# A change to a kernel

A Trainium2 kernel in Tile. Each change is traced through the code before it is run; then its result is given, and at the end why.

## The inputs

From the reference program:

~~~python
D_MODEL = 1024
BATCH = 1
SEQ = 256
DEPTH = 2
CHUNK = 64
Q_BLOCK = 128
N_MIXERS = 3
EPS = 1e-6
RET_HEADS = 4
RET_DK = D_MODEL
RET_DV = 2 * D_MODEL
RET_HK = RET_DK // RET_HEADS
RET_HV = RET_DV // RET_HEADS
RET_IN = 2 * RET_DK + 2 * RET_DV
ROPE_BASE = 10000.0
FOX_HEADS = 16
FOX_HD = 64
FOX_W = FOX_HEADS * FOX_HD
FOX_IN = 4 * FOX_W + FOX_HEADS
FOX_FORGET_BIAS = 2.0
GLA_HEADS = 4
GLA_DK = D_MODEL // 2
GLA_DV = D_MODEL
GLA_HK = GLA_DK // GLA_HEADS
GLA_HV = GLA_DV // GLA_HEADS
GLA_RANK = 16
GLA_TAU = 16.0
GLA_IN = 2 * GLA_DK + 2 * GLA_DV + GLA_RANK
MAX_POS_OFFSET = 100000
DEPTH_2 = 1
ATTN_WIDTH = D_MODEL // 2
ATTN_HEADS = 8
ATTN_HEAD_DIM = ATTN_WIDTH // ATTN_HEADS
DILATED_PAIRS = ((128, 1), (512, 4), (2048, 16))
ATTN_BLOCK = 128
ROPE_THETA = 10000.0
HGRN_WIDTH = D_MODEL - ATTN_WIDTH
HGRN_EXPAND = 128
HGRN_HEADS = HGRN_WIDTH // HGRN_EXPAND
HGRN_CHUNK = 16
MIX_WIDTH = ATTN_WIDTH + HGRN_WIDTH
NORM_EPS = 1e-6
_drawn_inputs = setup_inputs
def setup_inputs(seed=0):
    out = dict(first_inputs(seed))
    for name, value in second_inputs(seed + 1).items():
        if name != "x":
            out[name + "_2"] = value
    return out
def setup_inputs(seed=0):
    import zlib
    import numpy as np
    out = dict(_drawn_inputs(seed))
    spreads = {}
    factors = {'norm_g': 4.666,
     'fox_b_f': 3.889,
     'fox_q_gain': 8.0,
     'fox_k_gain': 8.0,
     'final_g': 4.754,
     'norm1_w_2': 4.29,
     'hgrn_norm_w_2': 6.869,
     'norm2_w_2': 4.286,
     'final_norm_w_2': 2.716}
    for name, (base, spread) in spreads.items():
        noise = np.random.default_rng([zlib.crc32(name.encode()), seed]).standard_normal(out[name].shape)
        drawn = base * np.exp(spread * noise) if base else spread * noise
        out[name] = __import__('jax').numpy.asarray(drawn.astype(out[name].dtype))
    for name, factor in factors.items():
        out[name] = (out[name] * factor).astype(out[name].dtype)
    return out
~~~

## The kernel

This version passes the check below. Parts that the changes do not touch are left out, as marked.

~~~python
import math
from contextlib import ExitStack
import numpy as np
import concourse.bass as bass
import concourse.tile as tile
from concourse import mybir
F32 = mybir.dt.float32
F32R = mybir.dt.float32r
BF16 = mybir.dt.bfloat16
I32 = mybir.dt.int32
AF = mybir.ActivationFunctionType
ALU = mybir.AluOpType
AX = mybir.AxisListType
PSUM = bass.MemoryType.PSUM
# ... lines 15 to 22 stand in the diff
NCB = 1024 + 6 * 32
V_MB, V_NG, V_QG, V_KG, V_BF, V_LB = 0, 48, 64, 65, 66, 67
NV = 67 + 8
N_A1, N_AV, N_AO = 8, 16, 8
N_BQ, N_BO = 16, 4
N_CI, N_CO = 14, 4
N_DG, N_DO = 22, 11
# ... lines 30 to 33 left out
        self.raw, self.split = {}, {}
        self.loaded = self.half = self.live = 0
        self.pos = {e: n for n, e in enumerate(entries)}
    def load(self):
        if self.loaded >= len(self.entries):
            return
        n = self.loaded
        e = self.entries[n]
        t = self.k.raw.tile([128, 2048], F32, tag="raw", name=f"raw{n}")
        self.k.nc.sync.dma_start(t, self.k.T["wbig"][e[1]] if e[0] == "w" else self.k.T["modt"][e[1]])
        self.raw[n] = t
        self.loaded += 1
# ... lines 46 to 86 left out
class Kernel:
    def __init__(self, ctx, nc, tc, T, tap=None):
        self.nc, self.tc, self.T = nc, tc, T
        self.tap = tap or (lambda *a: None)
        p = lambda name, **kw: ctx.enter_context(tc.tile_pool(name=name, **kw))
# ... lines 92 to 102 stand in the diff
        return f"{s}{self.n}"
    def u(self, shape=(128, 1024), dt=F32, name="u"):
        return self.up.tile(list(shape), dt, tag="u", name=self.nm(name))
    def h(self, shape=(128, 512), dt=F32, name="h"):
        return self.hp.tile(list(shape), dt, tag="h", name=self.nm(name))
    def small(self, n, name="s", dt=F32):
        return self.sm.tile([128, n], dt, tag="small", name=self.nm(name))
    def bank(self, name="ps"):
        return self.pp.tile([128, 512], F32, tag="ps", name=self.nm(name))
    def mm(self, out, lhsT, rhs, start, stop=True):
        self.nc.tensor.matmul(out, lhsT, rhs, start=start, stop=stop, skip_group_check=True)
    def lo_on_pool(self, i, hf):
# ... lines 115 to 120 stand in the diff
    def advance(self, g):
        try:
            next(g)
            return True
        except StopIteration:
            if g in self.sides:
                self.sides.remove(g)
            return False
# ... lines 129 to 132 left out
    def join(self, *gs):
        for g in gs:
            while g in self.sides:
                self.advance(g)
    def drain(self):
        while self.sides:
            for g in list(self.sides):
                self.advance(g)
    def rstd(self, out, ssq, scale, n, eps=EPS):
        v = self.nc.vector
        x = self.small(n, "nx")
        t = self.small(n, "nt")
# ... lines 145 to 151 stand in the diff
    def sumsq(self, out, x):
        junk = self.u(name="sq")
        self.nc.scalar.activation(junk, x, AF.Square, accum_out=out)
# ... lines 155 to 159 left out
    def hT(self, kb, tok=None):
# ... lines 161 to 164 left out
        ps = self.bank("fm")
# ... lines 166 to 175 left out
    def gemm_tm(self, groups, consume, before1=None):
        for tok in range(2):
            if tok and before1:
                before1()
            for g, tiles in enumerate(groups):
                ps = self.bank("tm")
                for half, i in enumerate(tiles):
                    hi, lo = self.ws.get(i)
                    for j in range(4):
                        kb = half * 4 + j
                        s = slice(j * 512, j * 512 + 512)
                        self.mm3(ps, self.hT(kb, tok), (hi[:, s], lo[:, s]), kb == 0, kb == 7)
                        if j == 1:
                            self.tick()
                    if tok == 1:
# ... lines 191 to 217 stand in the diff
        junk = self.u(name="mj")
        self.nc.vector.tensor_tensor_reduce(
            junk, raw[:, hf * 1024:hf * 1024 + 1024], self.cact, 1.0, 0.0, ALU.mult, ALU.add,
# ... lines 221 to 229 left out
    def gate_row(self, layer):
        nc, m, b = self.nc, self.modc, layer * 24 + 16
# ... lines 232 to 248 stand in the diff
        return row
    def transpose_split(self, src, tok, out_hi, out_lo, nblk, affine=None, w0=0):
        nc = self.nc
        ts = slice(tok * 128, tok * 128 + 128)
        for c in range(0, nblk, 4):
# ... lines 254 to 261 left out
            else:
# ... lines 263 to 272 left out
                nc.scalar.copy(oh, f3)
                nc.vector.tensor_tensor(ol, f3, oh, ALU.subtract)
# ... lines 275 to 386 stand in the diff
        ca = C.tile([128, NCA], F32, name="ca")
        self.vec = C.tile([128, NV], F32, name="vec")
        self.modc = C.tile([128, 48], F32, name="modc")
# ... lines 390 to 427 stand in the diff
        def operand(j):
            self.ws.need_mod(j)
            nc.vector.tensor_tensor(m[:, j:j + 1], m[:, j:j + 1], vec[:, V_MB + j:V_MB + j + 1], ALU.add)
            nc.vector.tensor_tensor(m[:, 8 + j:9 + j], m[:, 8 + j:9 + j], vec[:, V_MB + 8 + j:V_MB + 9 + j], ALU.add)
            nc.vector.scalar_tensor_tensor(
                m[:, 8 + j:9 + j], m[:, 8 + j:9 + j], 1.0, vec[:, V_NG + j:V_NG + j + 1], op0=ALU.add, op1=ALU.mult
            )
            full = self.h((128, 256), name="af")
# ... lines 436 to 492 stand in the diff
                nc.vector.bn_aggr(mv[:, 2 * t:2 * t + 2], st[:, 6 * t:6 * t + 6])
            mv3 = mv.rearrange("p (t c) -> p t c", c=2)
            self.rstd(rs[:, 0:2], mv3[:, :, 1], 1.0, 2)
            nc.vector.scalar_tensor_tensor(rs[:, 2:4], mv3[:, :, 0], -1.0, rs[:, 0:2], op0=ALU.mult, op1=ALU.mult)
            sg = gt.pop(h)
# ... lines 498 to 510 stand in the diff
                    vt[h] = self.u((128, 2, 512), name="v")
                nc.scalar.copy(vt[h][:, tok, :], ps)
            return f
        def consume_g(h):
            def f(g, tok, ps):
                if tok == 0:
                    gt[h] = self.u((128, 2, 512), name="g")
                nc.scalar.activation(gt[h][:, tok, :], ps, AF.Silu)
            return f
        for kind, h in (("v", 0), ("v", 1), ("g", 0), ("v", 2), ("g", 1), ("v", 3), ("g", 2), ("g", 3)):
# ... lines 521 to 528 stand in the diff
        self.ws_gate(0)
        self.new_hT()
        def mod1():
            while not self.ws.passed(19):
                yield
# ... lines 534 to 540 stand in the diff
            yield
        yield from self.gate_row(layer)
    def oT_of(self, kb, tok):
# ... lines 544 to 546 left out
    def edge(self, gen):
        self.edges = {}
        def f(tok, acc):
            self.edges[tok] = self.spawn(gen(tok, acc))
            self.advance(self.edges[tok])
        return f
    def attn_pair(self, p, q, k, v_of, v_ready, table, cum, out_of):
        nc = self.nc
        sb = [self.bank("s") for _ in range(2)]
# ... lines 556 to 566 left out
        sm = self.u((128, 2, 384), name="sm")
        nm, den = self.small(4), self.small(4)
# ... lines 569 to 574 left out
        for e in range(2):
            for t, (w, c) in enumerate(((128, 0), (256, 128))):
                j = 2 * e + t
                nc.scalar.activation(
                    sm[:, e, c:c + w], sm[:, e, c:c + w], AF.Exp, bias=nm[:, j:j + 1], scale=-1.0,
                    accum_out=den[:, j:j + 1],
                )
        nc.vector.reciprocal(den, den)
# ... lines 583 to 591 stand in the diff
            for j in range(3):
# ... lines 593 to 599 stand in the diff
        for e in range(2):
            o = ps[64 * e:64 * e + 64, off:off + 256]
# ... lines 602 to 608 stand in the diff
        nc, vec = self.nc, self.vec
        i0 = N_A1 + N_AV + N_AO
        C = self.const
        qT = [self.u((128, 4, 256), name="qT") for _ in range(2)]
        kT = [self.u((128, 4, 256), name="kT") for _ in range(2)]
        qcol = C.tile([128, 1], F32, name="qcol")
        nc.vector.tensor_scalar(qcol, vec[:, V_QG:V_QG + 1], -0.125, None, op0=ALU.mult)
        self.cb = C.tile([128, NCB], F32, name="cb")
# ... lines 617 to 624 left out
        ones = C.tile([96, 256], F32, name="ones256")
        nc.gpsimd.memset(ones, 1.0)
        def norm(ps, tok, dst, gain):
# ... lines 628 to 634 left out
            for c in range(2):
                nc.vector.tensor_tensor(
                    n[:, c * 512:c * 512 + 512].rearrange("p (h d) -> p h d", d=64),
# ... lines 638 to 646 stand in the diff
                    nc.tensor.transpose(tp[:, j * 128:j * 128 + 128], n[:, (c * 4 + j) * 128:(c * 4 + j) * 128 + 128], self.ident)
                nc.scalar.activation(
# ... lines 649 to 667 stand in the diff
            self.mm3(fp[0:96, 0:256], (wfh[:, kb, :], wfl[:, kb, :]), self.hT(kb), kb == 0, kb == 7)
        cum = C.tile([96, 256], BF16, name="cum")
        flags = set()
        def forget():
# ... lines 672 to 684 left out
            nc.vector.tensor_tensor(b, b, p, ALU.subtract)
# ... lines 686 to 692 stand in the diff
        outb = {}
# ... lines 694 to 706 left out
        def gated(m, full):
# ... lines 708 to 712 left out
                nc.gpsimd.tensor_tensor(f3, f3, sg[m // 2][:, blk, :], ALU.mult)
                nc.scalar.copy(oh, f3)
                nc.vector.tensor_tensor(ol, f3, oh, ALU.subtract)
# ... lines 716 to 722 stand in the diff
                if tok == 1:
                    flags.add(("v", c))
# ... lines 725 to 728 left out
        for m in range(4):
            def consume_g(ps, m=m):
                nc.scalar.activation(sg[m // 2][:, (m % 2) * 2:(m % 2) * 2 + 2, :], ps.rearrange("p (b t) -> p b t", t=256), AF.Silu)
                flags.add(("g", m))
            self.gemm_fm(i0 + m, consume_g)
        i0 += 4
# ... lines 735 to 744 stand in the diff
        nc, vec = self.nc, self.vec
        i0 = N_A1 + N_AV + N_AO + N_BQ + N_BO
        C = self.const
        cb = self.cb
        qT, kT = [self.u((128, 4, 256), name="dq")], [self.u((128, 4, 256), name="dk")]
# ... lines 750 to 753 left out
        flags = set()
        def rope(ps, tok, dst, scale):
            cos = cb[:, C_COS + tok * 64:C_COS + tok * 64 + 64]
            sin = cb[:, C_SIN + tok * 64:C_SIN + tok * 64 + 64]
            t1, t2 = self.h(name="t1"), self.h(name="t2")
            v3 = lambda x: x.rearrange("p (h d) -> p h d", d=64)
            nc.vector.tensor_tensor(v3(t1), v3(ps), cos.unsqueeze(1).to_broadcast([128, 8, 64]), ALU.mult)
            for a in range(2):
                w, r = slice(32 * a, 32 * a + 32), slice(32 - 32 * a, 64 - 32 * a)
# ... lines 763 to 781 stand in the diff
        f, q = self.u(name="f"), self.u(name="q")
# ... lines 783 to 799 left out
        vt = [self.h(name="vt") for _ in range(2)]
        hn = self.load_row("hnw", 512)
        self.n2row = self.load_row("n2w")
        self.oT = [(self.u((128, 4, 256), F32R, "oh"), self.u((128, 4, 256), F32R, "ol")) for _ in range(2)]
        def recur():
            K, T = self.u(name="K"), f
# ... lines 806 to 812 left out
            def small_level(n, K, Q):
# ... lines 814 to 820 left out
                p3 = ps[:, 0:256].rearrange("p (h t) -> p h t", t=32)
                if n == 0:
                    nc.vector.tensor_tensor(acc, p3, m, ALU.mult)
                else:
# ... lines 825 to 830 stand in the diff
                if lv < 7:
# ... lines 832 to 864 left out
                else:
# ... lines 866 to 870 left out
                    nc.scalar.copy(ao, ps.rearrange("p (h t) -> p h t", t=128))
# ... lines 872 to 884 stand in the diff
                nc.scalar.activation(sq, ps[t], AF.Square)
                nc.vector.tensor_reduce(ss[:, 4 * t:4 * t + 4], sq.rearrange("p (h d) -> p h d", d=128), AX.X, ALU.add)
# ... lines 887 to 890 left out
            for t in range(2):
                nc.vector.tensor_tensor(
                    on[t].rearrange("p (h d) -> p h d", d=128), ps[t].rearrange("p (h d) -> p h d", d=128),
# ... lines 894 to 904 stand in the diff
            m = p // 2
# ... lines 906 to 908 left out
        def finish(p):
            m = p // 2
            outb[m][1] += 1
            if outb[m][1] == 2:
                ps = outb[m][0].rearrange("p (b t) -> p b t", t=256)
# ... lines 914 to 924 stand in the diff
                    nc.scalar.activation(dst[tok], ps, AF.Silu)
                    nc.gpsimd.tensor_tensor(dst[tok], dst[tok], hn, ALU.mult)
                else:
                    nc.scalar.copy(dst[tok], ps)
                if tok == 1:
                    flags.add(flag)
            return f
# ... lines 932 to 940 stand in the diff
        self.fnrow = self.load_row("fnw")
        mT = [(self.u((128, 4, 256), F32R, "mh"), self.u((128, 4, 256), F32R, "ml")) for _ in range(6)]
        self.oT = mT
        gate = {}
# ... lines 945 to 954 stand in the diff
                nc.scalar.activation(gate[tok], ps, AF.Silu)
# ... lines 956 to 960 left out
        for n in range(4, 22):
            def consume(ps, n=n):
                t = self.h((128, 256), name="sg")
                nc.scalar.activation(t, ps[:, 0:256], AF.Silu)
                nc.vector.tensor_tensor(t, t, ps[:, 256:512], ALU.mult)
                oh, ol = (x[:, n % 4, :] for x in mT[n // 4])
                nc.scalar.copy(oh, t)
                nc.vector.tensor_tensor(ol, t, oh, ALU.subtract)
# ... lines 969 to 975 stand in the diff
        k = Kernel(ctx, nc, tc, T, tap)
# ... lines 977 to 986 left out
        k.ws = Stream(k, entries)
# ... lines 988 to 1029 left out
    for layer in range(2):
        pairs = [(j, 8 + j) for j in range(8)] + [(16 + 2 * j, 17 + 2 * j) for j in range(4)]
# ... lines 1032 to 1036 left out
    vec = np.zeros((128, NV), np.float32)
# ... lines 1038 to 1045 left out
    return dict(wbig=wbig, modt=modt, wf=wf, vec=vec)
# ... lines 1047 to 1053 left out
    dm = np.zeros((128, 4, 384), np.float64)
# ... lines 1055 to 1059 left out
    cb = np.zeros((128, NCB), np.float64)
# ... lines 1061 to 1068 left out
    ang = (np.arange(256, dtype=np.float32)[:, None] * inv[None, :]).astype(np.float64)
    c, sn = np.cos(ang), np.sin(ang)
    for tok in range(2):
# ... lines 1072 to 1080 left out
    return dict(ca=ca, dmask=dm.reshape(128, 1536).astype(np.float32), cb=cb.astype(np.float32))
def kernel(**inputs):
# ... lines 1083 to 1087 left out
    arrays["c"] = np.ascontiguousarray(a["c"])
    arrays["pos"] = np.ascontiguousarray(a["positions"])
# ... lines 1090 to 1096 stand in the diff
    T["out"] = nc.dram_tensor("out", (256, 1024), F32, kind="ExternalOutput").ap()
# ... lines 1098 to 1102 left out
~~~

## The check

Each version is built for the chip and then run in the instruction-level simulator with its race detector on. The run must end, and the outputs must be finite and agree with the reference within bounds. A version can fail by a data race, a semaphore race, a deadlock, NaN or inf, wrong values, a read of memory that it has not written, or a refusal by the build. The simulator fills memory that was never written with NaN and refuses most reads of bytes that still belong to an earlier tile. Tile gives a tile its slot at its first write; tiles of one tag take their slots in the order in which the code first writes them, while other ready work may be reordered; a deadlock over slots is found when the kernel is built. The race detector takes semaphore waits and drains, with what follows from them, as order. Queue order serves between TensorE's matmuls and transposes, except in the row-tile case below; on another engine it does not order a compute instruction's write after an earlier compute instruction's read, whatever the distance. It also counts as data races, when nothing orders them, two engines on one PSUM bank and 32-partition quadrant, reads included; two matmuls from different row tiles of one tiling mode into one bank and quadrant; and two Pool instructions in which different Q7 cores both read or both write the same 16 partitions, the cores being counted from each operand's start partition. A wait on an engine's compute instruction covers its earlier compute instructions. Most reads of SBUF or PSUM bytes last written under another tensor's name are refused, padding included.

## Change 1, to the kernel above

~~~diff
--- before.py
+++ after.py
@@ -15,8 +15,13 @@
 EPS = 1e-6
 D = 1024
 BIG = 1e30
-HB = 4
-RB = 3
+HB = 5
+RB = 4
+HOLD = 4
+WAIT = dict(
+    edge=6, readout=4, readout_t=4, norm=5, rope=4, soft=4, tr=2, fin=2,
+    level=2, lvl_last=2, rstats=3, rout=3, first=3, gate=2,
+)
 C_ID, C_INV, C_SEL = 0, 128, 129
 NCA = 145
 C_CAUS, C_DIL, C_COS, C_SIN, C_HM = 0, 384, 768, 896, 1024
@@ -92,11 +97,12 @@
         self.raw = p("raw", bufs=RB)
         self.wsp = p("wsp", bufs=HB)
         self.const = p("const", bufs=1)
-        self.up = p("up", bufs=18)
-        self.hp = p("hp", bufs=9)
+        self.up = p("up", bufs=17)
+        self.hp = p("hp", bufs=8)
         self.sm = p("sm", bufs=6)
         self.pp = p("pp", bufs=8, space=PSUM)
         self.sides = []
+        self.flags = set()
         self.n = 0
     def nm(self, s):
         self.n += 1
@@ -115,6 +121,14 @@
         if i < N_A1:
             return hf == 1
         return hf == 1 and i % 2 == 0
+    def wait(self, key):
+        for _ in range(WAIT[key]):
+            yield
+    def until(self, cond):
+        while not cond():
+            assert self.sides
+            for g in list(self.sides):
+                self.advance(g)
     def spawn(self, g):
         self.sides.append(g)
         return g
@@ -145,7 +159,10 @@
         v.tensor_scalar(x, ssq, scale, eps, op0=ALU.mult, op1=ALU.add)
         v.tensor_scalar(out.bitcast(I32), x.bitcast(I32), -0.5, float(0x5F3759DF), op0=ALU.mult, op1=ALU.add)
         v.tensor_scalar(x, x, -0.5, None, op0=ALU.mult)
-        for _ in range(3):
+        for _ in range(3 if n == 1 else 0):
+            v.tensor_scalar(t, out, out, x, op0=ALU.mult, op1=ALU.mult)
+            v.tensor_scalar(out, t, 1.5, out, op0=ALU.add, op1=ALU.mult)
+        for _ in range(0 if n == 1 else 3):
             v.tensor_tensor(t, out, out, ALU.mult)
             v.tensor_tensor(t, t, x, ALU.mult)
             v.scalar_tensor_tensor(out, t, 1.5, out, op0=ALU.add, op1=ALU.mult)
@@ -191,27 +208,38 @@
                         self.ws.done(i)
                     self.tick()
                 consume(g, tok, ps)
-    def gemm_out(self, tiles, oT, hold, consume, kper=2):
+    def gemm_out(self, tiles, oT, hold, consume, ready=None, final=False):
         accs = [[self.bank("oa") for _ in range(2)] for _ in range(2)]
-        nk = len(tiles) * kper
-        def part(n, tok):
+        tiles = list(tiles)
+        nk = len(tiles) * 2
+        def part(n, tok, cols=(0, 1), done=True):
+            if ready:
+                self.until(lambda: ready(n))
             hi, lo = self.ws.get(tiles[n])
-            for c in range(2):
-                for j in range(kper):
-                    kb = n * kper + j
+            for c in cols:
+                for j in range(2):
+                    kb = n * 2 + j
                     s = slice(j * 1024 + c * 512, j * 1024 + c * 512 + 512)
                     self.mm3(accs[tok][c], oT(kb, tok), (hi[:, s], lo[:, s]), kb == 0, kb == nk - 1)
-                if c == 1 and (tok == 1):
+                if c == 1 and tok == 1:
                     self.ws.done(tiles[n])
                 self.tick()
         head = len(tiles) - hold
         for n in range(head):
             part(n, 0)
             part(n, 1)
-        for tok in range(2):
+        for n in range(head, len(tiles)):
+            part(n, 0)
+        consume(0, accs[0])
+        if final:
+            for c in range(2):
+                for n in range(head, len(tiles)):
+                    part(n, 1, (c,))
+                consume(1 + c, accs[1])
+        else:
             for n in range(head, len(tiles)):
-                part(n, tok)
-            consume(tok, accs[tok])
+                part(n, 1)
+            consume(1, accs[1])
     def mod_block(self, i, hf, raw):
         layer, r = divmod(i, 12)
         blk = (r + 8 * hf) if r < 8 else 16 + 2 * (r - 8) + hf
@@ -232,17 +260,15 @@
         nc.vector.tensor_tensor(m[:, b:b + 8], m[:, b:b + 8], self.vec[:, V_MB + b:V_MB + b + 8], ALU.add)
         row = self.u(name="gate")
         self.grow = row
+        yield from self.wait("gate")
         for c in range(2):
-            dg = self.h(name="dg")
+            ps = self.bank("gr")
             for j in range(4):
-                nc.vector.tensor_scalar(
-                    dg[:, j * 128:j * 128 + 128], self.ident, m[:, b + c * 4 + j:b + c * 4 + j + 1], None, op0=ALU.mult
-                )
-            yield
-            ps = self.bank("gr")
-            self.mm(ps, self.ones, dg, True)
+                g = m[:, b + c * 4 + j:b + c * 4 + j + 1]
+                self.mm(ps[:, j * 128:j * 128 + 128], g.to_broadcast([128, 128]), self.ident, True)
             nc.scalar.copy(row[:, c * 512:c * 512 + 512], ps)
             yield
+        self.flags.add(("gate", layer))
     def load_row(self, name, w=1024):
         row = self.u(name="row")[:, :w]
         self.nc.sync.dma_start(row, self.T[name].to_broadcast([128, w]))
@@ -275,112 +301,130 @@
     def new_hT(self):
         self.hhi = self.const.tile([128, 8, 256], F32R, tag="hhi", name=self.nm("hhi"))
         self.hlo = self.const.tile([128, 8, 256], F32R, tag="hlo", name=self.nm("hlo"))
+    def halves(self, f):
+        for c in range(2):
+            f(c, slice(c * 512, c * 512 + 512))
+    def sq_halves(self, x):
+        ss = self.small(2, "ss")
+        junk = self.u(name="sq")
+        self.halves(lambda c, s: self.nc.scalar.activation(junk[:, s], x[:, s], AF.Square, accum_out=ss[:, c:c + 1]))
+        return ss
+    def row_rstd(self, ss):
+        r, t = self.small(1, "r"), self.small(1, "t")
+        self.nc.vector.tensor_tensor(t, ss[:, 0:1], ss[:, 1:2], ALU.add)
+        self.rstd(r, t, 1.0 / D, 1)
+        return r
+    def residual(self, tok, acc, gate=None):
+        v = self.nc.vector
+        x = self.u(name="x")
+        old = self.x[tok]
+        def f(c, s):
+            if gate is None:
+                v.tensor_tensor(x[:, s], acc[c], old[:, s], ALU.add)
+            else:
+                v.tensor_tensor(x[:, s], acc[c], gate[:, s], ALU.mult)
+                v.tensor_tensor(x[:, s], x[:, s], old[:, s], ALU.add)
+        self.halves(f)
+        self.x[tok] = x
+        return x
     def edge_AB(self, tok, acc):
         nc = self.nc
-        x1 = self.u(name="x1")
-        for c in range(2):
-            nc.vector.tensor_tensor(x1[:, c * 512:c * 512 + 512], acc[c], self.grow[:, c * 512:c * 512 + 512], ALU.mult)
-        nc.vector.tensor_tensor(x1, x1, self.x[tok], ALU.add)
-        self.x[tok] = x1
-        ss, r = self.small(1), self.small(1)
-        self.sumsq(ss, x1)
-        self.rstd(r, ss, 1.0 / D, 1)
+        x1 = self.residual(tok, acc, self.grow)
+        r = self.row_rstd(self.sq_halves(x1))
         xh = self.u(name="xh")
-        nc.scalar.activation(xh, x1, AF.Copy, scale=r)
-        for _ in range(4):
-            yield
+        nc.vector.tensor_scalar(xh[:, 0:512], x1[:, 0:512], r, None, op0=ALU.mult)
+        nc.scalar.activation(xh[:, 512:1024], x1[:, 512:1024], AF.Copy, scale=r)
+        yield from self.wait("edge")
         self.transpose_split(xh, tok, self.hhi, self.hlo, 8, (self.modc[:, 32:40], self.modc[:, 24:32]))
-        yield
     def edge_BC(self, tok, acc):
-        nc = self.nc
-        z = self.u(name="x2")
-        for c in range(2):
-            nc.vector.tensor_tensor(z[:, c * 512:c * 512 + 512], acc[c], self.grow[:, c * 512:c * 512 + 512], ALU.mult)
-        nc.vector.tensor_tensor(z, z, self.x[tok], ALU.add)
-        ss, r = self.small(2), self.small(2)
-        self.sumsq(ss[:, 0:1], z)
+        nc, v = self.nc, self.nc.vector
+        z = self.residual(tok, acc, self.grow)
         zf = self.u(name="zf")
-        nc.vector.tensor_tensor(zf, z, self.fgrow, ALU.mult)
-        self.sumsq(ss[:, 1:2], zf)
-        self.rstd(r[:, 0:1], ss[:, 0:1], 1.0 / D, 1)
+        sa = self.sq_halves(z)
+        self.halves(lambda c, s: v.tensor_tensor(zf[:, s], z[:, s], self.fgrow[:, s], ALU.mult))
+        sb = self.sq_halves(zf)
+        r = self.row_rstd(sa)
+        t, t2 = self.small(1, "t"), self.small(1, "t")
+        v.tensor_tensor(t, sb[:, 0:1], sb[:, 1:2], ALU.add)
+        v.tensor_scalar(t2, r, r, t, op0=ALU.mult, op1=ALU.mult)
+        r3, r23 = self.small(1, "r"), self.small(1, "r")
+        self.rstd(r3, t2, 1.0 / D, 1)
+        v.tensor_tensor(r23, r, r3, ALU.mult)
+        um = self.u(name="um")
+        self.halves(lambda c, s: v.scalar_tensor_tensor(um[:, s], zf[:, s], r23, self.n1row[:, s], op0=ALU.mult, op1=ALU.mult))
         x3 = self.u(name="x3")
-        nc.scalar.activation(x3, zf, AF.Copy, scale=r[:, 0:1])
+        nc.scalar.activation(x3, zf, AF.Copy, scale=r)
         self.x[tok] = x3
-        s2 = self.small(1)
-        nc.vector.tensor_tensor(s2, r[:, 0:1], r[:, 0:1], ALU.mult)
-        nc.vector.tensor_tensor(s2, s2, ss[:, 1:2], ALU.mult)
-        self.rstd(r[:, 1:2], s2, 1.0 / D, 1)
+        yield from self.wait("edge")
+        self.transpose_split(um, tok, self.hhi, self.hlo, 8)
+    def edge_CD(self, tok, acc):
+        v = self.nc.vector
+        x4 = self.residual(tok, acc)
+        r = self.row_rstd(self.sq_halves(x4))
         um = self.u(name="um")
-        nc.vector.scalar_tensor_tensor(um, x3, r[:, 1:2], self.n1row, op0=ALU.mult, op1=ALU.mult)
-        for _ in range(5):
-            yield
+        self.halves(lambda c, s: v.scalar_tensor_tensor(um[:, s], x4[:, s], r, self.n2row[:, s], op0=ALU.mult, op1=ALU.mult))
+        yield from self.wait("edge")
         self.transpose_split(um, tok, self.hhi, self.hlo, 8)
-        yield
-    def edge_CD(self, tok, acc):
-        nc = self.nc
-        x4 = self.u(name="x4")
-        for c in range(2):
+    def edge_out(self, step, acc):
+        nc, v = self.nc, self.nc.vector
+        tok = min(step, 1)
+        if step < 2:
+            self.x5, self.z5, self.s5 = self.u(name="x5"), self.u(name="z5"), self.small(2, "ss")
+            self.sq5 = self.u(name="sq")
+        x5, z5, ss = self.x5, self.z5, self.s5
+        for c in ((0, 1), (0,), (1,))[step]:
             s = slice(c * 512, c * 512 + 512)
-            nc.vector.tensor_tensor(x4[:, s], acc[c], self.x[tok][:, s], ALU.add)
-        self.x[tok] = x4
-        ss, r = self.small(1), self.small(1)
-        self.sumsq(ss, x4)
-        self.rstd(r, ss, 1.0 / D, 1)
-        um = self.u(name="um")
-        nc.vector.scalar_tensor_tensor(um, x4, r, self.n2row, op0=ALU.mult, op1=ALU.mult)
-        for _ in range(4):
-            yield
-        self.transpose_split(um, tok, self.hhi, self.hlo, 8)
-        yield
-    def edge_out(self, tok, acc):
-        nc = self.nc
-        x5 = self.u(name="x5")
-        for c in range(2):
-            s = slice(c * 512, c * 512 + 512)
-            nc.vector.tensor_tensor(x5[:, s], acc[c], self.x[tok][:, s], ALU.add)
-        ss, r = self.small(1), self.small(1)
-        self.sumsq(ss, x5)
-        self.rstd(r, ss, 1.0 / D, 1)
-        o = self.u(name="o")
-        nc.vector.scalar_tensor_tensor(o, x5, r, self.fnrow, op0=ALU.mult, op1=ALU.mult)
-        nc.sync.dma_start(self.T["out"][tok * 128:tok * 128 + 128, :], o)
+            v.tensor_tensor(x5[:, s], acc[c], self.x[tok][:, s], ALU.add)
+            nc.scalar.activation(self.sq5[:, s], x5[:, s], AF.Square, accum_out=ss[:, c:c + 1])
+            v.tensor_tensor(z5[:, s], x5[:, s], self.fnrow[:, s], ALU.mult)
+        if step != 1:
+            r = self.row_rstd(ss)
+            rows = slice(tok * 128, tok * 128 + 128)
+            v.tensor_scalar(z5[:, 0:512], z5[:, 0:512], r, None, op0=ALU.mult)
+            nc.sync.dma_start(self.T["out"][rows, 0:512], z5[:, 0:512])
+            nc.scalar.activation(z5[:, 512:1024], z5[:, 512:1024], AF.Copy, scale=r)
+            nc.scalar.dma_start(self.T["out"][rows, 512:1024], z5[:, 512:1024])
         yield
     def rope_tables(self):
-        nc, g = self.nc, self.nc.vector
+        nc, g = self.nc, self.nc.gpsimd
         TWO_PI = 2 * math.pi
         RND = 1.5 * 2.0 ** 23
-        pi_ = self.h((128, 256), I32, "posi")
-        nc.sync.dma_start(pi_, self.T["pos"].to_broadcast([128, 256]))
-        ang, n, r = (self.h((128, 256), F32, "rt") for _ in range(3))
-        g.tensor_copy(n, pi_)
+        W = [128, 256]
+        ang, n, r, t = (self.h(W, F32, "rt") for _ in range(4))
+        g.tensor_copy(n, self.posi)
         g.tensor_scalar(ang, n, self.inv, None, op0=ALU.mult)
+        def less(o, x, p):
+            g.tensor_scalar(t, n, p, None, op0=ALU.mult)
+            g.tensor_tensor(o, x, t, ALU.subtract)
         A = TWO_PI * 4096
         parts = [25600.0, 134.0, 1.921875]
         parts.append(float(np.float32(A - sum(parts))))
         g.tensor_scalar(n, ang, 1.0 / A, RND, op0=ALU.mult, op1=ALU.add)
         g.tensor_scalar(n, n, -RND, None, op0=ALU.add)
         for p in parts:
-            g.scalar_tensor_tensor(ang, n, -p, ang, op0=ALU.mult, op1=ALU.add)
+            less(ang, ang, p)
         B = [6.28125, 0.00193500518798828125]
         B.append(float(np.float32(TWO_PI - sum(B))))
+        PI = float(np.nextafter(np.float32(math.pi), np.float32(0)))
         out = []
         for shift in (0.0, 0.25):
-            t = self.const.tile([128, 256], F32, name=self.nm("trig"))
+            o = self.const.tile(W, F32, name=self.nm("trig"))
             g.tensor_scalar(n, ang, 1.0 / TWO_PI, shift, op0=ALU.mult, op1=ALU.add)
             g.tensor_scalar(n, n, RND, None, op0=ALU.add)
             g.tensor_scalar(n, n, -RND, None, op0=ALU.add)
-            g.scalar_tensor_tensor(r, n, -B[0], ang, op0=ALU.mult, op1=ALU.add)
-            g.scalar_tensor_tensor(r, n, -B[1], r, op0=ALU.mult, op1=ALU.add)
-            g.scalar_tensor_tensor(r, n, -B[2], r, op0=ALU.mult, op1=ALU.add)
-            PI = float(np.nextafter(np.float32(math.pi), np.float32(0)))
-            if shift:
-                g.tensor_scalar(r, r, math.pi / 2, PI, op0=ALU.add, op1=ALU.min)
-                g.tensor_scalar(r, r, -PI, None, op0=ALU.max)
-            else:
-                g.tensor_scalar(r, r, PI, -PI, op0=ALU.min, op1=ALU.max)
-            nc.scalar.activation(t, r, AF.Sin)
-            out.append(t)
-        self.sin, self.cos = out
+            less(r, ang, B[0])
+            less(r, r, B[1])
+            less(r, r, B[2])
+            g.tensor_scalar(r, r, math.pi / 2 if shift else 0.0, PI, op0=ALU.add, op1=ALU.min)
+            g.tensor_scalar(r, r, -PI, None, op0=ALU.max)
+            out.append((o, r if shift else None))
+            if not shift:
+                r0 = r
+                r = self.h(W, F32, "rt")
+        yield
+        self.sin, self.cos = out[0][0], out[1][0]
+        nc.scalar.activation(self.sin, r0, AF.Sin)
+        nc.scalar.activation(self.cos, r, AF.Sin)
     def stage_A(self):
         nc, T = self.nc, self.T
         C = self.const
@@ -390,38 +434,39 @@
         self.ones = C.tile([128, 128], F32, name="ones")
         self.x = [self.u(name="x0"), self.u(name="x1")]
         cb = self.u(name="cb")
+        self.posi = self.h((128, 256), I32, "posi")
+        for t in range(2):
+            nc.sync.dma_start(self.x[t], T["x"][t * 128:t * 128 + 128, :])
         nc.sync.dma_start(ca, T["ca"])
+        nc.sync.dma_start(cb, T["c"].to_broadcast([128, 1024]))
+        nc.sync.dma_start(self.vec, T["vec"])
         self.ident, self.inv = ca[:, C_ID:C_ID + 128], ca[:, C_INV:C_INV + 1]
         self.ca = ca
-        self.rope_tables()
-        nc.sync.dma_start(cb, T["c"].to_broadcast([128, 1024]))
-        nc.sync.dma_start(self.vec, T["vec"])
+        self.ws.load()
+        nc.sync.dma_start(self.posi, T["pos"].to_broadcast([128, 256]))
+        for _ in range(RB - 1):
+            self.ws.load()
+        trig = self.rope_tables()
+        self.advance(trig)
+        v = nc.vector
+        xT = [self.u((128, 4, 256), name="xT") for _ in range(2)]
+        ss, r = self.small(2), [self.small(1), self.small(1)]
+        junk = [self.u(name="sq") for _ in range(2)]
+        nc.scalar.activation(junk[0], self.x[0], AF.Square, accum_out=ss[:, 0:1])
+        v.tensor_tensor_reduce(junk[1], self.x[1], self.x[1], 1.0, 0.0, ALU.mult, ALU.add, ss[:, 1:2])
         for t in range(2):
-            nc.sync.dma_start(self.x[t], T["x"][t * 128:t * 128 + 128, :])
-        nc.vector.memset(self.ones, 1.0)
-        for _ in range(RB):
-            self.ws.load()
+            self.rstd(r[t], ss[:, t:t + 1], 1.0 / D, 1)
+        xh = [self.u(name="xh") for _ in range(2)]
+        nc.scalar.activation(xh[0], self.x[0], AF.Copy, scale=r[0])
+        v.tensor_scalar(xh[1], self.x[1], r[1], None, op0=ALU.mult)
         self.cact = self.u(name="cact")
         nc.scalar.activation(self.cact, cb, AF.Silu)
-        dm = [None] * 4
-        xT = [self.u((128, 4, 256), name="xT") for _ in range(2)]
-        ss, r = self.small(2), self.small(2)
         for t in range(2):
-            self.sumsq(ss[:, t:t + 1], self.x[t])
-        self.rstd(r, ss, 1.0 / D, 2)
-        for t in range(2):
-            xh = self.u(name="xh")
-            nc.scalar.activation(xh, self.x[t], AF.Copy, scale=r[:, t:t + 1])
             for c in range(2):
                 ps = self.bank("tx")
                 for j in range(4):
-                    nc.tensor.transpose(ps[:, j * 128:j * 128 + 128], xh[:, (c * 4 + j) * 128:(c * 4 + j) * 128 + 128], self.ident)
-                o = xT[c][:, :, t * 128:t * 128 + 128]
-                p3 = ps.rearrange("p (b t) -> p b t", t=128)
-                if c:
-                    nc.scalar.copy(o, p3)
-                else:
-                    nc.vector.tensor_copy(o, p3)
+                    nc.tensor.transpose(ps[:, j * 128:j * 128 + 128], xh[t][:, (c * 4 + j) * 128:(c * 4 + j) * 128 + 128], self.ident)
+                nc.scalar.copy(xT[c][:, :, t * 128:t * 128 + 128], ps.rearrange("p (b t) -> p b t", t=128))
         self.new_hT()
         m, vec = self.modc, self.vec
         acc = [self.bank("qk") for _ in range(8)]
@@ -436,57 +481,64 @@
             nc.vector.tensor_scalar(full, xT[j // 4][:, j % 4, :], m[:, 8 + j:9 + j], m[:, j:j + 1], op0=ALU.mult, op1=ALU.add)
             nc.scalar.copy(self.hhi[:, j, :], full)
             nc.vector.tensor_tensor(self.hlo[:, j, :], full, self.hhi[:, j, :], ALU.subtract)
+        dm = [self.u((128, 2, 384), name="dm") for _ in range(2)]
         for j in range(8):
             operand(j)
             hi, lo = self.ws.get(j)
-            if j == 6:
-                for h in range(4):
-                    dm[h] = self.h((128, 384), name="dm")
-                    nc.sync.dma_start(dm[h], T["dmask"][:, h * 384:h * 384 + 384])
+            if j == 2:
+                self.advance(trig)
+            if j == 7:
+                for h in range(2):
+                    nc.sync.dma_start(dm[h], T["dmask"][:, h * 768:h * 768 + 768].rearrange("p (a t) -> p a t", a=2))
             for b in range(16):
                 s = slice(b * 128, b * 128 + 128)
                 self.mm3(acc[b // 2][:, (b % 2) * 256:(b % 2) * 256 + 256], (hi[:, s], lo[:, s]), self.hT(j), j == 0 and b % 2 == 0, j == 7)
             self.ws.done(j)
-        qk = [None] * 8
-        def rope(b):
-            raw = self.h(name="qkr")
-            nc.scalar.copy(raw, acc[b])
-            o = self.u((128, 2, 256), name="qk")
-            x1, x2 = raw[:, 0:256], raw[:, 256:512]
-            e = nc.vector if b % 4 else nc.gpsimd
-            t1, t2 = self.h(name="r1"), self.h(name="r2")
-            r3 = raw.rearrange("p (a t) -> p a t", t=256)
-            e.tensor_tensor(t1.rearrange("p (a t) -> p a t", t=256), r3, self.cos.unsqueeze(1).to_broadcast([128, 2, 256]), ALU.mult)
-            e.tensor_tensor(t2.rearrange("p (a t) -> p a t", t=256), r3, self.sin.unsqueeze(1).to_broadcast([128, 2, 256]), ALU.mult)
-            e.tensor_tensor(o[:, 0, :], t1[:, 0:256], t2[:, 256:512], ALU.subtract)
-            e.tensor_tensor(o[:, 1, :], t1[:, 256:512], t2[:, 0:256], ALU.add)
-            qk[b] = o
+        raw = [self.u((128, 4, 256), name="qkr") for _ in range(4)]
+        for h in range(4):
+            for e in range(2):
+                nc.scalar.copy(raw[h][:, 2 * e:2 * e + 2, :], acc[4 * e + h].rearrange("p (a t) -> p a t", t=256))
+        qk = [None] * 4
         def ropes():
-            for b in (0, 4, 1, 5, 2, 6, 3, 7):
-                rope(b)
+            for h in range(4):
+                o = self.u((128, 4, 256), name="qk")
+                t1, t2 = self.u((128, 4, 256), name="r1"), self.u((128, 4, 256), name="r2")
+                v.tensor_tensor(t1, raw[h], self.cos.unsqueeze(1).to_broadcast([128, 4, 256]), ALU.mult)
+                v.tensor_tensor(t2, raw[h], self.sin.unsqueeze(1).to_broadcast([128, 4, 256]), ALU.mult)
+                half = lambda x: x.rearrange("p (e a) t -> p e a t", a=2)
+                v.tensor_tensor(half(o)[:, :, 0], half(t1)[:, :, 0], half(t2)[:, :, 1], ALU.subtract)
+                v.tensor_tensor(half(o)[:, :, 1], half(t1)[:, :, 1], half(t2)[:, :, 0], ALU.add)
+                qk[h] = o
                 yield
-        g_rope = self.spawn(ropes())
-        for _ in range(4):
-            self.advance(g_rope)
+                yield
+        self.spawn(ropes())
         vt, gt, P = {}, {}, {}
         self.oT = [(self.u((128, 4, 256), F32R, "oh"), self.u((128, 4, 256), F32R, "ol")) for _ in range(4)]
         def scores(h):
-            q, k = qk[h], qk[4 + h]
+            while qk[h] is None:
+                yield
+            yield
+            yield
+            q, k = qk[h][:, 0:2], qk[h][:, 2:4]
             ps = self.bank("sc")
             self.mm(ps[:, 0:256], k[:, 0, 0:128], q[:, 0, :], True)
             self.mm(ps[:, 0:256], k[:, 1, 0:128], q[:, 1, :], False)
             self.mm(ps[:, 256:384], k[:, 0, 128:256], q[:, 0, 128:256], False)
             self.mm(ps[:, 256:384], k[:, 1, 128:256], q[:, 1, 128:256], False)
             p = self.h((128, 384), name="P")
-            nc.vector.tensor_tensor(p, ps[:, 0:384], dm[h], ALU.mult)
+            nc.vector.tensor_tensor(p, ps[:, 0:384], dm[h // 2][:, h % 2, :], ALU.mult)
             P[h] = p
             yield
+        ready = set()
         def readout(h):
+            while h not in P:
+                yield
+            yield from self.wait("readout")
             o = [self.bank("pv") for _ in range(2)]
-            p, v = P.pop(h), vt.pop(h)
-            self.mm(o[0], p[:, 0:128], v[:, 0, :], True)
-            self.mm(o[1], p[:, 128:256], v[:, 0, :], True)
-            self.mm(o[1], p[:, 256:384], v[:, 1, :], False)
+            p, vh = P.pop(h), vt.pop(h)
+            self.mm(o[0], p[:, 0:128], vh[:, 0, :], True)
+            self.mm(o[1], p[:, 128:256], vh[:, 0, :], True)
+            self.mm(o[1], p[:, 256:384], vh[:, 1, :], False)
             st, mv, rs = self.small(12), self.small(4), self.small(4)
             for t in range(2):
                 nc.vector.bn_stats(st[:, 6 * t:6 * t + 6], o[t])
@@ -498,13 +550,13 @@
             on = self.u((128, 2, 512), name="on")
             for t in range(2):
                 nc.scalar.activation(on[:, t, :], o[t], AF.Identity, bias=rs[:, 2 + t:3 + t], scale=rs[:, t:t + 1])
-                nc.gpsimd.tensor_tensor(on[:, t, :], on[:, t, :], sg[:, t, :], ALU.mult)
-            yield
-            yield
-            yield
+                v.tensor_tensor(on[:, t, :], on[:, t, :], sg[:, t, :], ALU.mult)
+            yield from self.wait("readout_t")
             for t in range(2):
                 self.transpose_split(on[:, t, :], t, self.oT[h][0], self.oT[h][1], 4)
-            yield
+                if t == 0:
+                    yield
+            ready.add(h)
         def consume_v(h):
             def f(g, tok, ps):
                 if tok == 0:
@@ -521,8 +573,6 @@
             i = N_A1 + 2 * self.order_A.index((kind, h))
             self.gemm_tm([(i, i + 1)], (consume_v if kind == "v" else consume_g)(h))
             if kind == "v":
-                if h == 0:
-                    self.join(g_rope)
                 self.spawn(scores(h))
             else:
                 self.spawn(readout(h))
@@ -534,7 +584,7 @@
             self.mod_finish(1)
         self.spawn(mod1())
         i0 = N_A1 + N_AV
-        self.gemm_out(range(i0, i0 + N_AO), self.oT_of, 3, self.edge(self.edge_AB))
+        self.gemm_out(range(i0, i0 + N_AO), self.oT_of, HOLD, self.edge(self.edge_AB), lambda n: n // 2 in ready)
     order_A = [("v", 0), ("v", 1), ("g", 0), ("v", 2), ("g", 1), ("v", 3), ("g", 2), ("g", 3)]
     def gate_setup(self, layer):
         while not self.ws.passed(layer * 12 + 11):
@@ -583,9 +633,8 @@
         for e in range(2):
             for t, (w, c) in enumerate(((128, 0), (256, 128))):
                 j = 2 * e + t
-                nc.gpsimd.tensor_scalar(sm[:, e, c:c + w], sm[:, e, c:c + w], den[:, j:j + 1], None, op0=ALU.mult)
-        yield
-        yield
+                nc.vector.tensor_scalar(sm[:, e, c:c + w], sm[:, e, c:c + w], den[:, j:j + 1], None, op0=ALU.mult)
+        yield from self.wait("soft")
         pt = self.u((128, 2, 384), name="pt")
         pb = [self.bank("pt") for _ in range(2)]
         for e in range(2):
@@ -593,7 +642,7 @@
                 nc.tensor.transpose(pb[e][:, j * 128:j * 128 + 128], sm[:, e, j * 128:j * 128 + 128], self.ident)
         nc.scalar.copy(pt[:, 0, :], pb[0][:, 0:384])
         nc.vector.tensor_copy(pt[:, 1, :], pb[1][:, 0:384])
-        yield
+        yield from self.wait("tr")
         while not v_ready(p):
             yield
         ps, off, finish = out_of(p)
@@ -602,7 +651,10 @@
             self.mm(o, v_of(0, 2 * p + e), pt[:, e, 0:256], True, False)
             self.mm(o[:, 128:256], v_of(1, 2 * p + e), pt[:, e, 256:384], False)
         yield from finish(p)
-    def lane(self, pairs, *a):
+        yield
+    def lane(self, pairs, start, *a):
+        while not start():
+            yield
         for p in pairs:
             yield from self.attn_pair(p, *a)
     def stage_B(self):
@@ -638,9 +690,7 @@
                     ps[c].rearrange("p (h d) -> p h d", d=64),
                     r[:, c * 8:c * 8 + 8].unsqueeze(2).to_broadcast([128, 8, 64]), ALU.mult,
                 )
-            yield
-            yield
-            yield
+            yield from self.wait("norm")
             for c in range(2):
                 tp = self.bank("tq")
                 for j in range(4):
@@ -649,19 +699,17 @@
                     dst[c][:, :, tok * 128:tok * 128 + 128], tp.rearrange("p (b t) -> p b t", t=128), AF.Copy, scale=gain
                 )
                 yield
-        norms = []
+            normed.append(1)
+        normed = []
         def consume_qk(dst, gain):
             hold = {}
             def f(g, tok, ps):
                 hold[g] = ps
                 if g == 1:
-                    norms.append(self.spawn(norm([hold[0], hold[1]], tok, dst, gain)))
-                    self.advance(norms[-1])
+                    self.advance(self.spawn(norm([hold[0], hold[1]], tok, dst, gain)))
             return f
         self.join(self.edges[0])
         self.gemm_tm([(i0, i0 + 1), (i0 + 2, i0 + 3)], consume_qk(qT, qcol), lambda: self.join(self.edges[1]))
-        i0 += 4
-        self.gemm_tm([(i0, i0 + 1), (i0 + 2, i0 + 3)], consume_qk(kT, vec[:, V_KG:V_KG + 1]))
         i0 += 4
         fp = self.bank("f")
         for kb in range(8):
@@ -686,7 +734,8 @@
             nc.vector.tensor_copy(cum[64:96], b[64:96])
             yield
         self.advance(forget())
-        self.join(*norms)
+        self.gemm_tm([(i0, i0 + 1), (i0 + 2, i0 + 3)], consume_qk(kT, vec[:, V_KG:V_KG + 1]))
+        i0 += 4
         vt = [self.u(name="v") for _ in range(2)]
         sg = [self.u((128, 4, 256), name="sg") for _ in range(2)]
         self.oT = [(self.u((128, 4, 256), F32R, "oh"), self.u((128, 4, 256), F32R, "ol")) for _ in range(2)]
@@ -716,7 +765,7 @@
                 flags.add(("o", m))
         args = (qT, kT, lambda tok, h: vt[tok][:, h * 64:h * 64 + 64], lambda p: ("v", p // 4) in flags,
                 self.cb[:, C_CAUS:C_CAUS + 384], cum, out_of)
-        lanes = [self.spawn(self.lane(range(j, 8, 2), *args)) for j in range(2)]
+        lanes = [self.spawn(self.lane(range(j, 8, 2), lambda: len(normed) == 4, *args)) for j in range(2)]
         def consume_v(c):
             def f(g, tok, ps):
                 nc.scalar.copy(vt[tok][:, c * 512:c * 512 + 512], ps)
@@ -735,10 +784,11 @@
         self.ws_gate(1)
         self.fgrow = self.load_row("fgain")
         self.n1row = self.load_row("n1w")
-        self.join(*lanes)
-        self.drain()
         self.new_hT()
-        self.gemm_out(range(i0, i0 + N_BO), self.oT_of, 3, self.edge(self.edge_BC))
+        self.gemm_out(
+            range(i0, i0 + N_BO), self.oT_of, HOLD, self.edge(self.edge_BC),
+            lambda n: ("o", n) in flags and (n < N_BO - 1 or ("gate", 1) in self.flags),
+        )
     def ws_gate(self, layer):
         self.g_gate = self.spawn(self.gate_setup(layer))
     def stage_C(self):
@@ -763,19 +813,16 @@
                 nc.vector.tensor_tensor(
                     v3(t2)[:, :, w], v3(ps)[:, :, r], sin[:, w].unsqueeze(1).to_broadcast([128, 8, 32]), ALU.mult
                 )
-            nc.gpsimd.tensor_tensor(t1, t1, t2, ALU.add)
-            yield
-            yield
-            yield
+            nc.vector.tensor_tensor(t1, t1, t2, ALU.add)
+            yield from self.wait("rope")
             tp = self.bank("tq")
             for j in range(4):
                 nc.tensor.transpose(tp[:, j * 128:j * 128 + 128], t1[:, j * 128:j * 128 + 128], self.ident)
             nc.scalar.activation(dst[0][:, :, tok * 128:tok * 128 + 128], tp.rearrange("p (b t) -> p b t", t=128), AF.Copy, scale=scale)
-            yield
-        ropes = []
+            roped.append(1)
+        roped = []
         def consume_qk(g, tok, ps):
-            ropes.append(self.spawn(rope(ps, tok, (qT, kT)[g], (-0.125, 1.0)[g])))
-            self.advance(ropes[-1])
+            self.advance(self.spawn(rope(ps, tok, (qT, kT)[g], (-0.125, 1.0)[g])))
         self.join(self.edges[0])
         self.gemm_tm([(i0, i0 + 1), (i0 + 2, i0 + 3)], consume_qk, lambda: self.join(self.edges[1]))
         i0 += 4
@@ -825,6 +872,7 @@
                     tmp = self.h((128, 8, 32), name="mk")
                     nc.vector.tensor_tensor(tmp, p3, m, ALU.mult)
                     nc.gpsimd.tensor_tensor(acc, acc, tmp, ALU.add)
+            yield from self.wait("level")
             yield from small_level(0, K, q)
             for lv in range(8):
                 w = 1 << lv
@@ -872,13 +920,13 @@
                 K, Q, T = Kn, Qn, Tn
             while "i" not in flags:
                 yield
+            yield from self.wait("rstats")
             ps = [self.bank("ho") for _ in range(2)]
             for hd in range(4):
                 c = slice(hd * 128, hd * 128 + 128)
                 self.mm(ps[0][:, c], ad[:, 2 * hd, :], it[0][:, c], True)
                 self.mm(ps[1][:, c], ao[:, hd, :], it[0][:, c], True, False)
                 self.mm(ps[1][:, c], ad[:, 2 * hd + 1, :], it[1][:, c], False)
-            yield
             ss, r = self.small(8), self.small(8)
             for t in range(2):
                 sq = self.h(name="sq")
@@ -894,11 +942,10 @@
                     r[:, 4 * t:4 * t + 4].unsqueeze(2).to_broadcast([128, 4, 128]), ALU.mult,
                 )
                 nc.vector.tensor_tensor(on[t], on[t], gw[t], ALU.mult)
-            yield
-            yield
+            yield from self.wait("rout")
             for t in range(2):
                 self.transpose_split(on[t], t, self.oT[1][0], self.oT[1][1], 4)
-            yield
+            flags.add("rec")
         rec = self.spawn(recur())
         outb = {}
         def out_of(p):
@@ -914,11 +961,12 @@
                 oh, ol = (x[:, 2 * m:2 * m + 2, :] for x in self.oT[0])
                 nc.scalar.copy(oh, ps)
                 nc.vector.tensor_tensor(ol, ps, oh, ALU.subtract)
-                yield
-        self.join(*ropes)
+                flags.add(("o", 2 * m))
+                flags.add(("o", 2 * m + 1))
+            yield
         args = (qT, kT, lambda tok, h: vt[tok][:, h * 64:h * 64 + 64], lambda p: "v" in flags,
                 cb[:, C_DIL:C_DIL + 384], None, out_of)
-        lane = self.spawn(self.lane(range(4), *args))
+        lane = self.spawn(self.lane(range(4), lambda: len(roped) == 4, *args))
         def consume(dst, flag, gate=False):
             def f(g, tok, ps):
                 if gate:
@@ -932,9 +980,11 @@
         for c in (consume(vt, "v"), consume(it, "i"), consume(gw, "g", True)):
             self.gemm_tm([(i0, i0 + 1)], c)
             i0 += 2
-        self.join(lane, rec)
         self.new_hT()
-        self.gemm_out(range(i0, i0 + N_CO), self.oT_of, 3, self.edge(self.edge_CD))
+        self.gemm_out(
+            range(i0, i0 + N_CO), self.oT_of, HOLD, self.edge(self.edge_CD),
+            lambda n: ("o", n) in flags if n < 2 else "rec" in flags,
+        )
     def stage_D(self):
         nc = self.nc
         i0 = NT - N_DG - N_DO
@@ -945,10 +995,8 @@
         def first(tok, ps):
             full = self.h(name="mf")
             nc.vector.tensor_tensor(full, gate.pop(tok), ps, ALU.mult)
-            yield
-            yield
+            yield from self.wait("first")
             self.transpose_split(full, tok, mT[0][0], mT[0][1], 4)
-            yield
         def consume0(g, tok, ps):
             if g == 0:
                 gate[tok] = self.h(name="sg")
@@ -969,7 +1017,7 @@
             self.gemm_fm(i0, consume)
             i0 += 1
         self.join(*list(self.sides))
-        self.gemm_out(range(i0, i0 + N_DO), self.oT_of, 3, self.edge(self.edge_out))
+        self.gemm_out(range(i0, i0 + N_DO), self.oT_of, HOLD, self.edge(self.edge_out), final=True)
         self.drain()
 def build(nc, tc, T, tap=None):
     with ExitStack() as ctx:
@@ -1090,7 +1138,7 @@
     for name, src in (("fgain", a["final_g"]), ("n1w", a["norm1_w_2"]), ("n2w", a["norm2_w_2"]),
                       ("hnw", a["hgrn_norm_w_2"]), ("fnw", a["final_norm_w_2"])):
         arrays[name] = np.ascontiguousarray(src.reshape(1, -1))
-    nc = bacc.Bacc("TRN2", target_bir_lowering=False, num_devices=1)
+    nc = bacc.Bacc("TRN2", target_bir_lowering=False, num_devices=1, dynamic_dma_scratch_size=1024)
     T = {
         n: nc.dram_tensor(n, v.shape, mybir.dt.from_np(v.dtype), kind="ExternalInput").ap() for n, v in arrays.items()
     }
~~~

### Trace

1. Hunks in order.
- HB 4→5, RB 3→4, HOLD=4, WAIT table.
- `up` 18→17, `hp` 9→8; `self.flags`, `wait` and `until` added.
- `rstd` gets a pointer-scalar form for n == 1.
- `gemm_out` gets `ready`, `final` and a new tail order (four "oa" banks, oT tiles).
- `gate_row` uses a broadcast matmul, and the `ones` memset goes.
- Edges are rewritten by halves (tags u and small).
- `rope_tables` moves to Pool (tag h).
- Stage A loads are reordered; raw and dm become u tiles; readout sets `ready`.
- Attention gets new waits, a Vector multiply and a `start` gate.
- Stage B does k after forget, and its joins go.
- Stage C sets `("o", ..)` and `"rec"` flags, and its joins go.
- Stage D uses `final=True`. DMA scratch becomes 1024.

2. Space. raw grows 8 KiB, up shrinks 4 and hp shrinks 2. The wsp tile sizes are in lines left out, so no total can be formed. The scratch carveout shrinks in exchange. Nothing here is decided by the printed lines.

3. `rstd`, n == 1: `v.tensor_scalar(t, out, out, x, ...)` computes out·out·x, then (t+1.5)·out. Both pointer scalars are fp32 [128,1], and the Trainium skill (DVE scalar operands) requires only that two pointer scalars share a dtype. Legal, and the same value as before.

4. `gate_row`: lhsT is g broadcast over 128 columns and rhs is the identity, so out[m,n] = g[n], as wanted. Each of four matmuls has start True in one bank. The skill's PSUM page says that `first_mm` clears bits, not data, and nothing accumulates here, so earlier columns survive. The printed reader of `self.ones` is gone with the memset; unseen lines may read it, and that is not guessed.

5. `rope_tables` on Pool: SBUF operands only, all starting at partition 0. h tiles are posi, n, ang, t, r and a second r: six of eight. The Sin calls come at j == 2, before the copies and ropes that need them. The products n·25600 (n ≤ 4) and n·6.28125 (n below about 4096) are exact in fp32. Closed.

6. Stage A layout: `raw[h][:, 2e:2e+2]` takes `acc[4e+h]`, so q lies in 0:2 and k in 2:4. `scores` slices the same way. dm[h // 2][:, h % 2] matches the 768-column load. u tiles at the raw copies: x 2, cact 1, dm 2, raw 4, nine of 17. `gemm_out` there waits for `n // 2 in ready`: part n reads kb 2n and 2n+1, inside oT[n//2], which `readout(n//2)` has filled. Agrees.

7. Edges. In BC, x3 = zf·r and t2 = r²·Σzf², giving r3, with um = zf·r·r3·n1; same algebra. In `edge_out`, step 0 does both halves of token block 0, step 1 half 0 of block 1, and step 2 half 1 with the kept `x5`, `z5`, `s5`. With final, 11−4 = 7 head parts do both columns; the tail does c = 0 for n = 7..10, then c = 1, and `done` fires only at c == 1. Four held tiles against HB=5 leaves one free. Closed.

8. Stage B without its join. N_BO − HOLD = 0, so the order is part(0..3, tok 0), consume, part(0..3, tok 1). Does `ready(n)` cover what part n reads? `gated(m)` ends with `flags.add(("o", m))`, and one such bank carries two 256-token blocks, 2m and 2m+1. Part n reads kb = n*2 + j, that is 2n and 2n+1. The index agrees. In PSUM, four accs, two outb banks and two pb banks make at most eight.

9. Stage C, same question. One oT pair holds 4 blocks, and oT[0] is attention. `finish(p)` has m = p // 2 and writes `x[:, 2 * m:2 * m + 2, :] for x in self.oT[0]`, then adds ("o", 2m) and ("o", 2m+1).
- After p = 1: m = 0, blocks 0,1 written, flags ("o",0) and ("o",1).
- After p = 3: m = 1, blocks 2,3 written, flags ("o",2) and ("o",3).
- `ready` is `("o", n) in flags if n < 2`. Part 0 reads kb 0,1 and needs m = 0: right. Part 1 reads kb 2,3 and needs m = 1, but its condition ("o",1) was met at m = 0.
The flags count blocks where the reader counts weight tiles of two blocks. ("o",2) and ("o",3) are never tested.

10. Can the lane be finished anyway? The removed `self.join(lane, rec)` used to force it. After the lane is spawned, three `gemm_tm` calls follow, each with 2 tokens × 2 halves × 2 ticks = 8, so 24 ticks. A pair costs at least soft 4 + tr 2 + finish 1 + the trailing yield 1 = 8 advances, with more possible in left-out lines. Pair 0 cannot pass `v_ready` before "v" is set near tick 8. Taking one advance per side per tick (tick's body is left out), pair 0 ends about tick 10, pair 1 about 18, pair 2 about 26 and pair 3 about 34. Part(0, 0) adds 2 ticks. Part(1, 0) is therefore written at about tick 26, before `finish(3)`. `until` returns at once because ("o",1) is present.

11. Consequence: `mm3(accs[0][c], oT(2, 0), ...)` and kb = 3 read hi and lo blocks 2,3 of the new oT[0] before any instruction in code order has written them. Tile's dependency tracking sees a read first and the write later, so the write is made to follow the read. The slot is a recycled u slot, so those bytes were last written under another tile's name. The read would be refused; fresh bytes would be NaN.

12. Remaining places. Parts 2 and 3 wait for "rec", added after both transposes into oT[1]: closed. Stage D joins all sides before its output gemm: closed. The forget move keeps i0 stepping by 4 for q and then for k: closed. Lane start waits for four `normed` or `roped` entries, one per spawned generator: closed.

13. Weighing: the stage C flag mismatch depends on trace order, not run-time schedule, so it is met on every run if the tick count holds. Slot pressure and the space total stay only possible. The forecast is a read of oT[0] blocks 2,3 that still hold another tile's data.

Verdict before the run: it reads memory that it has not written, or goes out of bounds (chance of passing: 8 in 100).

### Result

The version read memory that it had not written, or went out of bounds.

~~~text
RuntimeError: Attempt to read data for sbuf tensor oh449_4005 (id: 545) accessed memory that's potentially conflicting with
  - K484_4273 (line 111, 
~~~

## Trying a fix

Steps 9 to 11 found it. The read tensor oh449_4005 (id 545) is likely stage C's oT[0] hi tile; the conflicting K484_4273 is a recurrence tile. Part 1 needs m = 1, hence ("o", 2), so `ready` must test 2n. Stages A and B index correctly.

~~~diff
--- before.py
+++ after.py
@@ -984,5 +984,5 @@
         self.gemm_out(
             range(i0, i0 + N_CO), self.oT_of, HOLD, self.edge(self.edge_CD),
-            lambda n: ("o", n) in flags if n < 2 else "rec" in flags,
+            lambda n: ("o", 2 * n) in flags if n < 2 else "rec" in flags,
         )
     def stage_D(self):
~~~

Part 0 still waits for ("o", 0); part 1 now waits for ("o", 2), added after `finish(3)` writes blocks 2 and 3. `until` keeps advancing the lane, so the wait ends. While it runs, two "oa" banks, one out bank and the lane's pair leave three of eight for the recurrence. No tile is added. A later fault in stage D, which the stopped run never reached, is the main risk. Chance of passing: 85 in 100.

The patched version passed the check.

The pass confirms that part 1 ran too early and that the new test holds it back; the patched version was not run on a chip. The patch cures the fault and gives up only the early start of part 1. "so `ready` must test 2n" is too strong: `finish` adds `("o", 2 * m)` and `("o", 2 * m + 1)` together, so a test of 2n + 1, or a changed writer, would serve as well.

## Why change 1 failed

The check refuses most reads of bytes last written under another tensor's name, this matmul's among them, so each block needs its write earlier in code order than its read. Before the change, `self.join(lane, rec)` gave that order by finishing the lane first.

A chip would be harmed (not run): the program itself places the read before the write, so the product would use stale bytes.

The trace in hindsight. The forecast before the first run was right. Step 9 decided it, and step 11 gave the consequence.

Step 8's bound is false: "four accs, two outb banks and two pb banks make at most eight". Two lanes are spawned and each asks for two "pt" banks, so that list is 4 + 2 + 4 = 10, besides the "s" banks. Nothing printed shows that they are ever all live together.

Step 10's 24 ticks and 8 advances recount correctly, but its order of about tick 26 against 34 rests on the left-out body of `tick`. The failing run and the pass together bear out that part 1 did come too early. The pass of the patched version settles step 2's open space total and the bank doubt, for the simulator's build.

To carry over. When a join is replaced by per-part flags, list for each part the blocks it reads and the event that writes the last of them, and check that the flag tested for that part is set only after that event; where writer and reader count in different units, convert the index.
